# Regrouped job rounds for the second projection pass over groups 2 and 3 (`visit` in `phase_as`)

A Trainium2 kernel in Tile, reviewed for correctness before it was run.

## The reference

~~~python
import jax, jax.numpy as jnp
from jax import lax
import numpy as np
D_MODEL = 1024
BATCH = 1
SEQ = 2048
DEPTH = 1
HEAD_DIM = 64
RWKV_HEADS = 8
RWKV_WIDTH = RWKV_HEADS * HEAD_DIM
DECAY_LORA = 32
AAA_LORA = 32
ATTN_HEADS = 8
ATTN_WIDTH = ATTN_HEADS * HEAD_DIM
MIX_WIDTH = RWKV_WIDTH + ATTN_WIDTH
Q_RANK = 256
KV_RANK = 128
IDX_HEADS = 4
IDX_DIM = 64
TOPK_MAX = 256
Q_BLOCK = 128
NORM_EPS = 1e-6
LN_EPS = 1e-5
GN_EPS = 64e-5
SHIFT_SIZES = [RWKV_WIDTH, RWKV_WIDTH, RWKV_WIDTH, DECAY_LORA, AAA_LORA]
SHIFT_COLS = sum(SHIFT_SIZES)
IN_SIZES = [SHIFT_COLS, RWKV_WIDTH, Q_RANK, KV_RANK, IDX_DIM, IDX_HEADS, ATTN_WIDTH]
IN_COLS = sum(IN_SIZES)
SHIFT_SPLITS = np.cumsum(SHIFT_SIZES)[:-1].tolist()
IN_SPLITS = np.cumsum(IN_SIZES)[:-1].tolist()
kernel_name = "hymba_rwkv7_dsa_hybrid"
def rmsnorm(x, g):
    xf = x.astype(jnp.float32)
    y = xf * lax.rsqrt(jnp.mean(xf * xf, axis=-1, keepdims=True) + NORM_EPS)
    return (y * g.astype(jnp.float32)).astype(x.dtype)
def layernorm(x, g, b):
    xf = x.astype(jnp.float32)
    mu = jnp.mean(xf, axis=-1, keepdims=True)
    var = jnp.mean(jnp.square(xf - mu), axis=-1, keepdims=True)
    y = (xf - mu) * lax.rsqrt(var + LN_EPS)
    return (y * g.astype(jnp.float32) + b.astype(jnp.float32)).astype(x.dtype)
def rwkv7_scan(r, decay, k, v, kk, a):
    B, T, H, D = r.shape
    tm = lambda t: jnp.moveaxis(t, 1, 0)
    def step(S, inp):
        r_t, w_t, k_t, v_t, kk_t, a_t = inp
        sa = jnp.einsum('bhij,bhj->bhi', S, -kk_t)
        S = (S * w_t[:, :, None, :]
             + sa[..., None] * (kk_t * a_t)[:, :, None, :]
             + v_t[..., None] * k_t[:, :, None, :])
        return S, jnp.einsum('bhij,bhj->bhi', S, r_t)
    S0 = jnp.zeros((B, H, D, D), jnp.float32)
    _, y = lax.scan(step, S0, (tm(r), tm(decay), tm(k), tm(v), tm(kk), tm(a)))
    return jnp.moveaxis(y, 0, 1)
def rwkv7_branch(p_shift, gate, mu_shift, w0, w_up, a0, a_up, k_k, k_a, r_k, gn_g, gn_b):
    B, T, _ = p_shift.shape
    f32 = jnp.float32
    prev = jnp.pad(p_shift, ((0, 0), (1, 0), (0, 0)))[:, :-1]
    xs = p_shift + (prev - p_shift) * mu_shift
    r, k, v, wd, ad = jnp.split(xs, SHIFT_SPLITS, axis=-1)
    wlog = -jax.nn.softplus(-(w0 + jnp.tanh(wd) @ w_up)) - 0.5
    decay = jnp.exp(-jnp.exp(wlog.astype(f32)))
    a = jax.nn.sigmoid((a0 + ad @ a_up).astype(f32))
    heads = lambda t: t.astype(f32).reshape(B, T, RWKV_HEADS, HEAD_DIM)
    r, k, v, a, decay = heads(r), heads(k), heads(v), heads(a), heads(decay)
    kk = k * k_k.astype(f32)
    kk = kk / jnp.maximum(jnp.sqrt(jnp.sum(kk * kk, axis=-1, keepdims=True)), 1e-12)
    k = k * (1.0 + (a - 1.0) * k_a.astype(f32))
    y = rwkv7_scan(r, decay, k, v, kk, a)
    mu = jnp.mean(y, axis=-1, keepdims=True)
    var = jnp.mean(jnp.square(y - mu), axis=-1, keepdims=True)
    y = (y - mu) * lax.rsqrt(var + GN_EPS) * gn_g.astype(f32) + gn_b.astype(f32)
    y = y + jnp.sum(r * k * r_k.astype(f32), axis=-1, keepdims=True) * v
    y = y.reshape(B, T, RWKV_WIDTH).astype(gate.dtype)
    return y * jax.nn.silu(gate)
def dsa_branch(q_down, kv_down, k_idx_raw, w_idx, gate, q_norm_g, kv_norm_g,
               w_uq, w_uk, w_uv, w_qidx, kidx_g, kidx_b):
    B, T, _ = q_down.shape
    f32 = jnp.float32
    c_q = rmsnorm(q_down, q_norm_g)
    c_kv = rmsnorm(kv_down, kv_norm_g)
    q = (c_q @ w_uq).reshape(B, T, ATTN_HEADS, HEAD_DIM)
    q_abs = jnp.einsum('bthd,hrd->bthr', q, w_uk) * (HEAD_DIM ** -0.5)
    q_idx = (c_q @ w_qidx).reshape(B, T, IDX_HEADS, IDX_DIM)
    k_idx = layernorm(k_idx_raw, kidx_g, kidx_b).astype(f32)
    w_i = w_idx * (IDX_HEADS ** -0.5)
    topk = min(TOPK_MAX, T // 4)
    nb = T // Q_BLOCK
    blocks = lambda t: jnp.moveaxis(t.reshape(B, nb, Q_BLOCK, *t.shape[2:]), 1, 0)
    key_pos = jnp.arange(T)
    def attend(args):
        qa, qi, wi, t0 = args
        q_pos = t0 + jnp.arange(Q_BLOCK)
        causal = key_pos[None, :] <= q_pos[:, None]
        logits = jnp.einsum('bqhd,bsd->bqhs', qi.astype(f32), k_idx)
        score = jnp.einsum('bqh,bqhs->bqs', wi.astype(f32), jax.nn.relu(logits))
        score = jnp.where(causal[None], score, -jnp.inf)
        _, idx = lax.top_k(score, topk)
        c_sel = jax.vmap(lambda c, i: c[i])(c_kv, idx).astype(f32)
        valid = idx <= q_pos[None, :, None]
        s = jnp.einsum('bqhr,bqkr->bhqk', qa.astype(f32), c_sel)
        s = jnp.where(valid[:, None], s, -jnp.inf)
        p = jax.nn.softmax(s, axis=-1)
        return jnp.einsum('bhqk,bqkr->bqhr', p, c_sel)
    o_lat = lax.map(attend, (blocks(q_abs), blocks(q_idx), blocks(w_i), jnp.arange(nb) * Q_BLOCK))
    o_lat = jnp.moveaxis(o_lat, 0, 1).reshape(B, T, ATTN_HEADS, KV_RANK).astype(gate.dtype)
    o = jnp.einsum('bthr,hrd->bthd', o_lat, w_uv).reshape(B, T, ATTN_WIDTH)
    return o * jax.nn.silu(gate)
def hybrid_layer(x, norm_g, w_in, mu_shift, w0, w_up, a0, a_up, k_k, k_a, r_k, gn_g, gn_b,
                 q_norm_g, kv_norm_g, w_uq, w_uk, w_uv, w_qidx, kidx_g, kidx_b, w_out):
    xn = rmsnorm(x, norm_g)
    p = xn @ w_in
    p_shift, g_rwkv, q_down, kv_down, k_idx_raw, w_idx, g_attn = jnp.split(p, IN_SPLITS, axis=-1)
    y_rwkv = rwkv7_branch(p_shift, g_rwkv, mu_shift, w0, w_up, a0, a_up, k_k, k_a, r_k, gn_g, gn_b)
    y_attn = dsa_branch(q_down, kv_down, k_idx_raw, w_idx, g_attn, q_norm_g, kv_norm_g,
                        w_uq, w_uk, w_uv, w_qidx, kidx_g, kidx_b)
    y = jnp.concatenate([y_rwkv, y_attn], axis=-1) @ w_out
    return x + y
def setup_inputs(seed: int = 0) -> dict:
    key = jax.random.key(seed)
    ks = jax.random.split(key, 24)
    L = DEPTH
    f32 = jnp.float32
    nrm = lambda k, shape, scale: scale * jax.random.normal(k, shape, f32)
    gain = lambda k, shape: 1.0 + 0.05 * jax.random.normal(k, shape, f32)
    hd = (L, RWKV_HEADS, HEAD_DIM)
    return {
        "x": nrm(ks[0], (BATCH, SEQ, D_MODEL), 1.0),
        "norm_g": gain(ks[1], (L, D_MODEL)),
        "w_in": nrm(ks[2], (L, D_MODEL, IN_COLS), D_MODEL ** -0.5),
        "mu_shift": jax.random.uniform(ks[3], (L, SHIFT_COLS), f32),
        "w0": jax.random.uniform(ks[4], (L, RWKV_WIDTH), f32, -2.0, 2.0),
        "w_up": nrm(ks[5], (L, DECAY_LORA, RWKV_WIDTH), 0.5 * DECAY_LORA ** -0.5),
        "a0": nrm(ks[6], (L, RWKV_WIDTH), 0.5),
        "a_up": nrm(ks[7], (L, AAA_LORA, RWKV_WIDTH), 0.5 * AAA_LORA ** -0.5),
        "k_k": 0.85 + 0.05 * jax.random.normal(ks[8], hd, f32),
        "k_a": gain(ks[9], hd),
        "r_k": nrm(ks[10], hd, 0.1),
        "gn_g": gain(ks[11], hd),
        "gn_b": nrm(ks[12], hd, 0.02),
        "q_norm_g": gain(ks[13], (L, Q_RANK)),
        "kv_norm_g": gain(ks[14], (L, KV_RANK)),
        "w_uq": nrm(ks[15], (L, Q_RANK, ATTN_WIDTH), Q_RANK ** -0.5),
        "w_uk": nrm(ks[16], (L, ATTN_HEADS, KV_RANK, HEAD_DIM), KV_RANK ** -0.5),
        "w_uv": nrm(ks[17], (L, ATTN_HEADS, KV_RANK, HEAD_DIM), KV_RANK ** -0.5),
        "w_qidx": nrm(ks[18], (L, Q_RANK, IDX_HEADS * IDX_DIM), Q_RANK ** -0.5),
        "kidx_g": gain(ks[19], (L, IDX_DIM)),
        "kidx_b": nrm(ks[20], (L, IDX_DIM), 0.02),
        "w_out": nrm(ks[21], (L, MIX_WIDTH, D_MODEL), MIX_WIDTH ** -0.5),
        "final_g": gain(ks[22], (D_MODEL,)),
    }
def reference(x, norm_g, w_in, mu_shift, w0, w_up, a0, a_up, k_k, k_a, r_k, gn_g, gn_b,
              q_norm_g, kv_norm_g, w_uq, w_uk, w_uv, w_qidx, kidx_g, kidx_b, w_out, final_g):
    for l in range(DEPTH):
        x = hybrid_layer(x, norm_g[l], w_in[l], mu_shift[l], w0[l], w_up[l], a0[l], a_up[l],
                         k_k[l], k_a[l], r_k[l], gn_g[l], gn_b[l], q_norm_g[l], kv_norm_g[l],
                         w_uq[l], w_uk[l], w_uv[l], w_qidx[l], kidx_g[l], kidx_b[l], w_out[l])
    return rmsnorm(x, final_g)
_drawn_inputs = setup_inputs
def setup_inputs(seed=0):
    import zlib
    import numpy as np
    out = dict(_drawn_inputs(seed))
    spreads = {}
    factors = {'k_k': 200.0,
     'gn_g': 9.408,
     'gn_b': 24.479,
     'q_norm_g': 6.994,
     'kv_norm_g': 8.0,
     'kidx_g': 7.665,
     'kidx_b': 8.0,
     'w_up': 2.828,
     'k_a': 2.845,
     'r_k': 2.78}
    for name, (base, spread) in spreads.items():
        noise = np.random.default_rng([zlib.crc32(name.encode()), seed]).standard_normal(out[name].shape)
        drawn = base * np.exp(spread * noise) if base else spread * noise
        out[name] = __import__('jax').numpy.asarray(drawn.astype(out[name].dtype))
    for name, factor in factors.items():
        out[name] = (out[name] * factor).astype(out[name].dtype)
    return out
~~~

## The kernel before

This version deadlocked:

~~~text
DeadlockException: Deadlock detected!
Tile wraw_1193_6714 (needed by I-6715, InstDMACopy from kernel.py::450) is waiting for a slot of tag 'wraw' of pool 'pX' (bufs=1); all of that tag's slots are held by wraw_1190_6708.
Tile m1_1156_6532 (needed by I-6533, InstTensorCopy from kernel.py::496) is waiting for a slot of tag 'm1' of pool 'pX' (bufs=1); all of that tag's slots are held by m1_1113_6293.
Tile wh_1191_6710 (needed by I-6712, InstActivation from kernel.py::453) is waiting for a slot of tag 'wh' of pool 'pX' (bufs=3); all of that tag's slots are held by wh_1033_5880, wh_1145_6480, wh_1148_6486.
Tile rs_1106_6249 (needed by I-6250, InstTensorTensor from kernel.py::109) is waiting for a slot of tag 'rs' of pool 'pX' (bufs=2); all of that tag's slots are held by rs_1061_6026, rs_1085_6137.
Tile t2_1112_6288 (needed by I-6290, InstTensorTensor from kernel.py::530) is waiting for a slot of tag 't2' of pool 'pX' (bufs=6); all of that tag's slots are held by t2_1057_6015, t2_1081_6124, t2_1088_6170, t2_1089_6171, t2_1102_6236, t2_1111_6287.
Tile tr_1153_6522 (needed by I-6523, InstMatmult from kernel.py::650) is waiting for a slot of tag 'tr' of pool 'pXp' (bufs=2); all of that tag's slots are held by tr_1110_6283, tr_1151_6515.
Tile pm_1170_6599 (needed by I-6600, InstMatmult from kernel.py::490) is waiting for a slot of tag 'pm' of pool 'pXp' (bufs=3); all of that tag's slots are held by pm_1107_6251, pm_1150_6490, pm_1158_6539.
[cut]
~~~

Parts that the change does not touch are left out, as marked.

~~~python
from contextlib import ExitStack, contextmanager
import concourse.bass as bass
import concourse.tile as tile
from concourse import mybir
from concourse._compat import with_exitstack
F32 = mybir.dt.float32
F32R = mybir.dt.float32r
BF16 = mybir.dt.bfloat16
I32 = mybir.dt.int32
U16 = mybir.dt.uint16
F16 = mybir.dt.float16
AF = mybir.ActivationFunctionType
OP = mybir.AluOpType
AX = mybir.AxisListType
PSUM = bass.MemoryType.PSUM
T = 2048
D = 1024
NB = 16
NG = 4
KD = 8
HD = 64
NP = 4
TOPK = 256.0
BIG = 2.0 ** 100
STEPS = 12
LOW = -3.0e38
DEC = 0.6065306597126334
C_R, C_K, C_V, C_WD, C_GR, C_QD, C_KV, C_KI, C_WI, C_GA = (
    0, 512, 1024, 1536, 1600, 2112, 2368, 2496, 2560, 2564)
@with_exitstack
def kernel_body(ctx: ExitStack, tc: tile.TileContext, x, norm_g, w_in, mu_shift, w0, w_up, a0, a_up,
# ... lines 32 to 34 left out
    V, S, G, PE = nc.vector, nc.scalar, nc.gpsimd, nc.tensor
# ... lines 36 to 40 left out
    consts = ctx.enter_context(tc.tile_pool(name="consts", bufs=1))
    def const(shape, dt, name):
        return consts.tile(shape, dt, name=name, tag=name)
# ... lines 44 to 117 left out
    def pools(stack, name, side):
        return (stack.enter_context(tc.tile_pool(name=name, bufs=1, side=side, reuse_waits="tile")),
                stack.enter_context(tc.tile_pool(name=name + "p", bufs=1, side=side, space=PSUM, reuse_waits="tile")))
    with ExitStack() as left, ExitStack() as right:
# ... lines 122 to 136 left out
        rows = env["ps"].tile([128, 512], F32, name="rows", tag="po", bufs=3)
# ... lines 138 to 144 left out
    if dbg:
        for n in dbg:
            v = locals().get(n)
            for i, t in enumerate(v if isinstance(v, list) else [v]):
# ... lines 149 to 152 left out
                o = nc.dram_tensor(f"dbg_{n}_{i}", list(t.shape), t.dtype, kind="ExternalOutput").ap()
# ... lines 154 to 157 left out
def picker(e, tls, KI, wi_a, wi_s, fast, spare=None):
# ... lines 159 to 179 left out
    def queries(j):
# ... lines 181 to 187 left out
        for hp in range(2):
            pq = e.pss.tile([128, 2, 256], F32, name=nm("lg"), tag="lg", bufs=2)
# ... lines 190 to 200 left out
    def scores(b, qh, ql):
# ... lines 202 to 204 left out
        for c0 in range(0, n, 512):
            w = min(512, n - c0)
            wp = max(w, 256)
            for h in range(4):
                lg = e.pss.tile([128, 512], F32, name=nm("lg"), tag="lg", bufs=2)
# ... lines 210 to 231 left out
    def quick(b, xs, on_act):
        n = (b + 1) * 128
        TE = G if on_act else V
# ... lines 235 to 387 left out
def again(env):
    e = NS(env)
    with ExitStack() as st:
        e.ps_, e.pss = e.pools(st, "pS", "left")
        def tls(shape, dt, tag, bufs=1):
            return e.ps_.tile(shape, dt, name=e.nm(tag), tag=tag, bufs=bufs)
        KI = tls([128, T], F32R, "KI")
# ... lines 395 to 407 left out
def phase_as(env):
# ... lines 409 to 412 left out
    def tl(shape, dt, tag, bufs=1):
        return pa.tile(shape, dt, name=nm(tag), tag=tag, bufs=bufs)
    def pst(shape, tag, bufs=1):
        return ps.tile(shape, F32, name=nm(tag), tag=tag, bufs=bufs)
    def t2(dt=F32):
        return tl([128, 512], dt, "t2", 6)
    def tls(shape, dt, tag, bufs=1):
        return e.ps_.tile(shape, dt, name=nm(tag), tag=tag, bufs=bufs)
    gb = tl([128, D], F32, "gb")
    dma(gb, bass.AP(tensor=e.norm_g.tensor, offset=e.norm_g.offset, ap=[[0, 128], [1, D]]))
    KI = tls([128, T], F32R, "KI")
# ... lines 424 to 455 left out
    XH, XL = {}, {}
# ... lines 457 to 553 left out
    def index_group(g, t, qr):
# ... lines 555 to 558 left out
        rsq = row_rsqrt(sqs, 1, 1.0 / 256, 1e-6)
        pt = pst([128, 4, 64], "tr", 2)
        for k in range(4):
            PE.transpose(pt[:, k], t[0:64, k * 128:(k + 1) * 128], ident[0:64, 0:64])
        kn = t2().rearrange("p (a b c) -> p a b c", a=4, b=2)
        st = tl([128, 4, 6], F32, "bst", 2)
        mv = tl([128, 4, 2], F32, "bmv", 2)
        rs = tl([128, 4], F32, "brs", 2)
        for k in range(4):
            V.bn_stats(st[:, k], pt[:, k])
            V.bn_aggr(mv[:, k], st[:, k])
        ve = tl([128, 4], F32, "bve", 2)
        V.tensor_scalar(ve, mv[:, :, 1], 1e-5, None, op0=OP.add)
        rpow(rs, ve)
        for k in range(4):
            V.tensor_scalar(kn[:, k], pt[:, k][:, None, :].to_broadcast([128, 2, 64]),
                            mv[:, k, 0:1], rs[:, k:k + 1], op0=OP.subtract, op1=OP.mult)
        pk = pst([128, 512], "tr", 2)
        for k in range(4):
            PE.transpose(pk[:, k * 128:(k + 1) * 128], kn[:, k].rearrange("p a b -> p (a b)"), ident)
        kf = t2()
        V.tensor_scalar(kf, pk, e.kig, e.kib, op0=OP.mult, op1=OP.add)
        sl = slice(g * 512, g * 512 + 512)
        S.activation(KI[:, sl], kf, AF.Copy)
        V.tensor_tensor(KI[64:128, sl], kf[64:128], f32(KI)[64:128, sl], op=OP.subtract)
        pt = pst([128, 4, 4], "sm", 1)
        for k in range(4):
            PE.transpose(pt[:, k], t[64:68, k * 128:(k + 1) * 128], ident[64:68, 64:68])
        S.activation(wi_a[:, 4 * g:4 * g + 4], pt, AF.Abs, scale=0.5)
        S.activation(wi_s[:, 4 * g:4 * g + 4], pt, AF.Sign)
        pb = row_spread(rsq, 1)
        ch = tls([128, 2, 512], F32R, "qh")
        cl = tls([128, 2, 512], F32R, "ql")
        for j in range(2):
            V.scalar_tensor_tensor(qr[j], qr[j], e.qgc[:, j:j + 1], pb, op0=OP.mult, op1=OP.mult)
            split(qr[j], ch[:, j], cl[:, j])
        dma(e.d_cq[0][:, :, sl], f32(ch))
        dma(e.d_cq[1][:, :, sl], f32(cl))
        for p in range(NP):
            pq = pst([128, 512], "pm", 3)
            cs = slice(p * 128, p * 128 + 128)
            for j in range(2):
                PE.matmul(pq, uq[0][:, j, cs], ch[:, j], start=j == 0, stop=False)
                PE.matmul(pq, uq[0][:, j, cs], cl[:, j], start=False, stop=False)
                PE.matmul(pq, uq[1][:, j, cs], ch[:, j], start=False, stop=j == 1)
            split_store(pq, e.d_q, (slice(None), p, sl))
    def lora(pm, g):
        xs = shift(pm, 12, e.mu_w, e.om_w)
        for r0 in (0, 64):
            S.activation(xs[r0:r0 + 32], xs[r0:r0 + 32], AF.Tanh)
        wh = tl([128, 512], F32R, "lh", 1)
        wl = tl([128, 512], F32R, "ll", 1)
        S.activation(wh, xs, AF.Copy)
        V.tensor_tensor(wl, xs, f32(wh), op=OP.subtract)
        def part(p, which, bias, dst):
            def finish():
                pl = pst([128, 512], "tr", 2)
                sl = slice(p * 128, p * 128 + 128)
                PE.matmul(pl, w2s[:, which, sl], wh, start=True, stop=False)
                PE.matmul(pl, w2s[:, which, sl], wl, start=False, stop=True)
                at = t2()
                S.activation(at, pl, AF.Sigmoid, bias=bias[:, p:p + 1])
                dma(dst[p][:, g * 512:g * 512 + 512], at)
            return finish
        return [part(p, *x) for p in range(NP) for x in ((1, e.a0c, e.d_a), (0, e.w0c, e.d_sw))]
    ukv = {}
    def latent_weights():
        raw = tl([128, KD, 128], F32, "wraw", 1).rearrange("p a b -> p (a b)").rearrange("p (a b) -> p a b", a=2)
        dma(raw[:, 0].rearrange("p (h d) -> p h d", h=8), e.w_uk[0].rearrange("h r d -> r h d"))
        dma(raw[:, 1].rearrange("p (h d) -> p h d", h=8), e.w_uv[0].rearrange("h r d -> r h d"))
        for i, n in enumerate(("wh", "wl")):
            ukv[i] = tl([128, KD, 128], F32R, n, 3).rearrange("p a b -> p (a b)").rearrange("p (a b) -> p a b", a=2)
        split(raw, ukv[0], ukv[1])
    def latent(pm, g):
        t = t2()
        S.activation(t, pm, AF.Copy)
        sq = t2()
        S.activation(sq, t, AF.Square)
        rs = row_rsqrt([sq], 1, 1.0 / 128, 1e-6)
        parts = []
        wh, wl = ukv[0], ukv[1]
        def norm():
            pb = row_spread(rs, 1)
            V.scalar_tensor_tensor(t, t, e.kvgc, pb, op0=OP.mult, op1=OP.mult)
            parts.extend((t2(F32R), t2(F32R)))
            split(t, *parts)
        def keys_of(p):
            def job():
                h, l = parts
                pk = pst([128, 512], "tr", 2)
                ws = slice(p * 128, p * 128 + 128)
                PE.matmul(pk, wh[:, 0, ws], h, start=True, stop=False)
                PE.matmul(pk, wh[:, 0, ws], l, start=False, stop=False)
                PE.matmul(pk, wl[:, 0, ws], h, start=False, stop=True)
                split_store(pk, e.d_kt, (slice(None), p, slice(g * 512, g * 512 + 512)))
            return job
        def values_of(k):
            def job():
                h, l = parts
                pv = pst([128, 512], "tr", 2)
                ts = slice(k * 128, k * 128 + 128)
                PE.matmul(pv, h[:, ts], wh[:, 1], start=True, stop=False)
                PE.matmul(pv, l[:, ts], wh[:, 1], start=False, stop=False)
                PE.matmul(pv, h[:, ts], wl[:, 1], start=False, stop=True)
                v = t2()
                V.tensor_copy(v, pv)
                dma(e.d_vt[:, 4 * g + k], v.rearrange("p (a b) -> p a b", a=NP))
            return job
        return [norm] + [f(i) for i in range(4) for f in (keys_of, values_of)]
    def keys(p):
        def job(pm, g):
            gsl = slice(g * 512, g * 512 + 512)
            ks = shift(pm, 4 + p, e.mu_r[:, 4 + p:5 + p], e.om_r[:, 4 + p:5 + p])
            dma(e.d_k[p][:, gsl], ks)
            sq = t2()
            S.activation(sq, ks, AF.Square, scale=e.kkc[:, p:p + 1])
            rs = row_rsqrt([sq], 2, None, None, floor=1e-24)
            def finish():
                pb = row_spread(rs, 2)
                kk = t2()
                V.scalar_tensor_tensor(kk, ks, e.kkc[:, p:p + 1], pb, op0=OP.mult, op1=OP.mult)
                dma(e.d_kk[p][:, gsl], kk)
            return finish
        return job
    def shifted(p, blk, dst):
        def job(pm, g):
            xs = shift(pm, blk + p, e.mu_r[:, blk + p:blk + p + 1], e.om_r[:, blk + p:blk + p + 1])
            dma(dst[p][:, g * 512:g * 512 + 512], xs)
        return job
    def gate(p, dst):
        def job(pm, g):
            sg = t2()
            S.activation(sg, pm, AF.Silu)
            dma(dst[p][:, g * 512:g * 512 + 512], sg)
        return job
    jobs = dict(kv=([(0, C_KV, 128)], latent), lora=([(0, C_WD, 64), (64, C_WD, 64)], lora))
    for p in range(NP):
        c = p * 128
        jobs.update({f"r{p}": ([(0, C_R + c, 128)], shifted(p, 0, e.d_r)), f"gr{p}": ([(0, C_GR + c, 128)], gate(p, e.d_gr)),
                     f"k{p}": ([(0, C_K + c, 128)], keys(p)), f"v{p}": ([(0, C_V + c, 128)], shifted(p, 8, e.d_v)),
                     f"ga{p}": ([(0, C_GA + c, 128)], gate(p, e.d_ga))})
    def visit(gs, rounds, nxt=()):
        late = []
        for i, names in enumerate(rounds):
            some = [(load_w(jobs[n][0]), jobs[n][1]) for n in names.split()]
            if "kv" in names.split():
                latent_weights()
            for gi, g in enumerate(gs):
                for w, job in some:
                    pm = proj(w, g)
                    for _ in range(2):
                        if late:
                            late.pop(0)()
                    f = job(pm, g)
                    if f:
                        late += f if isinstance(f, list) else [f]
                if i == len(rounds) - 1:
                    while late:
                        late.pop(0)()
                    if nxt:
                        x_again(nxt[gi])
            yield
    def index_weights():
        raws = tls([128, 2, KD, 128], F32, "xm", 1)
        ws = [load_w([(0, C_KI, 64), (64, C_WI, 4)], pad=True)]
        if not hasattr(e, "kig"):
            e.__dict__.update(e.vectors())
            env.update(e.__dict__)
        return ws + [load_w([(0, C_QD + j * 128, 128)], raw=raws[:, j]) for j in range(2)]
    def mix(main, other, skip):
        for i, _ in enumerate(main):
            if i not in skip:
                next(other, None)
    def gates(gs, rounds):
        for names in rounds:
            some = [(load_w(jobs[n][0]), jobs[n][1]) for n in names.split()]
            for g in gs:
                for w, job in some:
                    job(proj(w, g), g)
    order = (2, 3, 0, 1)
    x_group(2)
    ws = index_weights()
    query_weights()
    x_group(3)
    for i, g in enumerate(order):
        t, qr = index_proj(g, ws)
        index_group(g, t, qr)
        if i < 2:
            x_group(order[i + 2])
    lora_weights()
    stored = dma(e.d_ki, f32(KI))
    with tc.issue_after(stored.ins):
        dma(e.d_wo, e.w_out[0].rearrange("(m p) d -> p m d", p=128))
    dma(e.d_wi, wi)
    setup_s()
    shares = choose((7, 6, 5, 4, 3, 1, 2))
    for _ in range(2):
        next(shares)
    mix(visit((0, 1), ["r0 gr0 k0", "lora v0 ga0", "kv r1", "gr1 k1", "v1 ga1", "r2 gr2", "k2 v2", "ga2 r3", "gr3 k3",
                       "v3 ga3"], (2, 3)), shares, (3, 6))
    mix(visit((2, 3), ["r0 k0", "lora v0", "kv r1", "k1 v1", "r2 k2", "v2 r3", "k3 v3"]), shares, (2, 4, 6))
    for _ in shares:
        pass
def phase_r(env):
    e = NS(env)
    nc, tc, pa, ps, dma, V, S, G, PE, f32, rpow, nm, ident = (
        e.nc, e.tc, e.pr, e.psr, e.dma, e.V, e.S, e.G, e.PE, e.f32, e.rpow, e.nm, e.ident)
    C = 64
    NC = 4
    W = 2 * C
    NU = 2 * NC
    HALF = (slice(0, 64), slice(64, 128))
    Q = [slice(32 * q, 32 * q + 32) for q in range(4)]
    ORDER = mybir.DependencyInfo(mybir.DependencyClass.NoSync, mybir.DependencyReason.DATA)
    def tl(shape, dt, tag, bufs=1):
        return pa.tile(shape, dt, name=nm(tag), tag=tag, bufs=bufs)
    def pst(shape, tag, bufs=1):
        return ps.tile(shape, F32, name=nm(tag), tag=tag, bufs=bufs)
    restart = tl([128, NC, C], F32, "restart")
    V.memset(restart, 1.0)
    V.memset(restart[:, :, 0:1], 0.0)
    mask = tl([128, 2, 2, C], F32, "mask")
    V.memset(mask, 1.0)
    for i in range(2):
        V.memset(mask[HALF[i], i, 0], -1.0)
        V.memset(mask[64 * i:64 * i + 32, i, 0, 32:64], 1.0)
        for hs in HALF:
            for m, op in ((0, OP.is_gt), (1, OP.is_ge)):
                G.affine_select(mask[hs, i, m], mask[hs, i, m], pattern=[[1, C]], base=0, channel_multiplier=-1,
                                compare_op=op, fill=0.0)
    hsum = tl([128, 2, 64], F32, "hsum")
    V.memset(hsum, 0.0)
    for h in range(2):
        V.memset(hsum[HALF[h], h], 1.0)
    SB = []
    for j in range(2):
        SB.append(tl([128, 2, 2, 2, 64], F32, f"S{j}"))
        G.memset(SB[j], 0.0)
    fl = lambda t: t.rearrange("p a b -> p (a b)")
    def prep(tq, i, eC, scaled_after):
        sl = slice(tq * W, tq * W + W)
        u = NS(dict(ps=(i, 2 + i), sl=sl, i=i))
        ld = tl([128, 5, NC, C], F32, "ld", 2)
        u.vt = tl([128, 2, C + W], F32, "vt", 4)
        dma(ld.rearrange("p q (g o) c -> p q g (o c)", g=2),
            e.d_rw.rearrange("p q (g i) t -> p q g i t", i=2)[:, :, :, i, sl])
        v = e.d_v4.rearrange("p (g i) t -> p g i t", i=2)[:, :, i]
        if tq:
            dma(u.vt, v[:, :, tq * W - C:tq * W + W])
        else:
            dma(u.vt[:, :, C:], v[:, :, sl])
        if not tq:
            G.memset(u.vt[:, :, 0:C], 0.0)
        sw, kk, a, r, k = (ld[:, n] for n in range(5))
        u.r = r
        half = [slice(2 * g, 2 * g + 2) for g in range(2)]
        L = tl([128, NC, C], F32, "L")
        V.tensor_tensor_scan(fl(L), fl(restart), fl(sw), 0.0, OP.mult, OP.add)
        eL = eLs[i]
        S.activation(eL[:, :, 1:], L, AF.Exp, scale=-DEC)
        S.activation(L, L, AF.Exp, scale=DEC)
        u.eC = eC[:, i]
        S.activation(u.eC, eL[:, :, C], AF.Copy)
        u.X = tl([128, NC, 2, C], F32, "X", 6)
        u.BK = tl([128, NC, 2, C], F32, "BK", 4)
        bp, kp = u.BK[:, :, i], u.BK[:, :, 1 - i]
        V.tensor_tensor(bp, kk, a, op=OP.mult)
        ka = tl([128, NC, C], F32, "ka")
        for p, hf in zip(u.ps, half):
            V.tensor_scalar(ka[:, hf], a[:, hf], e.kac[:, p:p + 1], e.oka[:, p:p + 1], op0=OP.mult, op1=OP.add)
        V.tensor_tensor(k, k, ka, op=OP.mult)
        V.tensor_tensor(kp, k, L, op=OP.mult)
        V.tensor_tensor(bp, bp, L, op=OP.mult)
        V.tensor_tensor(u.X[:, :, 0], kk, eL[:, :, 0:C], op=OP.mult)
        V.tensor_tensor(u.X[:, :, 1], r, eL[:, :, 1:], op=OP.mult)
        u.E = tl([128, 2, NC, 2 * C], F32, "E", 6)
        mk = mask[:, i].rearrange("p a b -> p (a b)")[:, None, :].to_broadcast([128, NC, 2 * C])
        pe = [pst([128, NC, 2 * C], "rp", 2) for h in range(2)]
        for c in range(NC):
            for h in range(2):
                PE.matmul(pe[h][:, c], u.BK[HALF[h], c].rearrange("p a b -> p (a b)"),
                          u.X[HALF[h], c].rearrange("p a b -> p (a b)"), start=True, stop=True)
        for h in range(2):
            V.tensor_tensor(u.E[:, h], pe[h], mk, op=OP.mult)
        for p, hf in zip(u.ps, half):
            V.scalar_tensor_tensor(r[:, hf], r[:, hf], e.rkc[:, p:p + 1], k[:, hf], op0=OP.mult, op1=OP.mult)
        pb = pst([128, 2, W], "rp", 2)
        PE.matmul(fl(pb), fl(hsum), fl(u.r), start=True, stop=True)
        u.bv = tl([128, 2, W], F32, "bv", 8)
        V.tensor_tensor(u.bv, pb, u.vt[:, :, C:], op=OP.mult)
        bk = u.BK.rearrange("p c a b -> p c (a b)")
        with tc.issue_after(scaled_after):
            G.tensor_tensor(bk, bk, u.eC[:, :, None].to_broadcast([128, NC, 2 * C]), op=OP.mult)
        return u
    def prep2(u):
        u.BT = tl([128, NC, 128], F32, "BT", 4)
        u.SV = tl([128, NC, 128], F32, "SV", 4)
        pt = pst([128, NC, 128], "rp", 2)
        for c in range(NC):
            PE.transpose(pt[:, c], u.BK[:, c].rearrange("p a b -> p (a b)"), ident)
        S.activation(u.BT, pt, AF.Copy)
        pt = pst([128, NC, 128], "rp", 2)
        for c in range(NC):
            g, o = divmod(c, 2)
            if u.i:
                PE.transpose(pt[0:64, c], u.vt[:, g, (o + 1) * C:(o + 2) * C], ident)
            else:
                PE.transpose(pt[:, c], u.vt[:, g, o * C:o * C + 128], ident)
        hs = HALF[1 - u.i]
        S.activation(u.SV[hs], pt[hs], AF.Copy)
    def systems(us):
        du = e.dram([2, 2, NU, 32, 32], F32, nm("du"))
        A = tl([128, 32, 32], F32, "A")
        for i, u in enumerate(us):
            for k in range(2):
                ps_ = slice(64 * i + k * 32, 64 * i + k * 32 + 32)
                dma(du[i, k].rearrange("u s t -> s u t"),
                    u.E[ps_, :, :, k * 32:k * 32 + 32].rearrange("s h c t -> s (h c) t"))
        dma(A.rearrange("l s t -> l (s t)"),
            du.rearrange("i k u s t -> (i k u) (s t)")[None].to_broadcast([4, 32, 1024]))
        return A
    def inverse(A):
        dx = e.dram([2, 2, NU, 32, 32], F32, nm("dx"))
        Xr = tl([128, 8, 32], F32, "Xr")
        G.memset(Xr, 0.0)
        for j in range(4):
            G.memset(Xr.rearrange("p i t -> p (i t)")[32 * j:32 * j + 32, j:256:36], 1.0)
        tmp = tl([128, 8, 32], F32, "Xtmp")
        for s in range(31):
            m, w = s // 4 + 1, 31 - s
            G.tensor_tensor(tmp[:, :m, :w], Xr[:, :m, s:s + 1].to_broadcast([128, m, w]),
                            A[:, s:s + 1, s + 1:].to_broadcast([128, m, w]), op=OP.mult)
            m_ = G.tensor_tensor(Xr[:, :m, s + 1:], Xr[:, :m, s + 1:], tmp[:, :m, :w], op=OP.add)
        dma(dx.rearrange("i k u (r j) t -> j (i k u) r t", j=4), Xr)
        TT = tl([128, NU, 32], F32, "TT", 2)
        for i in range(2):
            for k in range(2):
                dma(TT[Q[2 * i + k]], dx[i, k].rearrange("u s t -> s u t"))
        return TT, m_.ins
    def chain(us, TT, eC, y, n, o):
        j = (2 * n + o) % 2
        S0, S1 = SB[j], SB[1 - j]
        slots = [(i, g, h) for g in range(2) for h in range(2) for i in range(2)]
        def read(plane, pr):
            first = {}
            for g, i in ((0, 0), (0, 1), (1, 0), (1, 1)):
                m = PE.matmul(pr[HALF[i], g], us[i].X[:, 2 * g + o, plane], fl(S0[:, i, g]),
                              start=i not in first, stop=False, skip_group_check=True)
                if i in first:
                    tc.add_manual_dep(m.ins, first[i].ins.name, ORDER, reason="first of its half")
                else:
                    first[i] = m
            for i, g, h in slots:
                rows = slice(0, 128) if plane else HALF[1 - i]
                m = PE.matmul(pr[HALF[i], g, HALF[h]], us[i].E[rows, h, 2 * g + o, plane * C:plane * C + C],
                              us[i].SV[rows, 2 * g + o, HALF[h]], start=False, stop=True, skip_group_check=True)
                tc.add_manual_dep(m.ins, first[i].ins.name, ORDER, reason="first of its half")
            return pr
        def solve(k):
            for i, g, h in slots:
                r = Q[2 * i + k]
                PE.matmul(pz[r, g, HALF[h]], TT[r, h * NC + 2 * g + o], R[r, g, HALF[h]], start=True, stop=True,
                          skip_group_check=True)
            for i, u in enumerate(us):
                r = Q[2 * i + k]
                S.activation(u.SV[r, o::2], pz[r], AF.Copy, scale=-1.0)
        R = tl([128, 2, 128], F32, "R")
        both = pst([128, 2, 2, 128], "ch", 1)
        pr, pz = read(0, both[:, 0]), both[:, 1]
        S.activation(R, pr, AF.Copy)
        SP = tl([128, 2, 2, 64], F32, "SP")
        for h in range(2):
            V.tensor_tensor(SP[HALF[h]], S0[HALF[h], :, :, h],
                            eC[HALF[h]].rearrange("p i (g o) -> p i g o", o=2)[:, :, :, o:o + 1].to_broadcast([64, 2, 2, 64]),
                            op=OP.mult)
        solve(0)
        for i, g, h in slots:
            c = 2 * g + o
            PE.matmul(pr[Q[2 * i + 1], g, HALF[h]], us[i].E[Q[2 * i], h, c, 32:64], us[i].SV[Q[2 * i], c, HALF[h]],
                      start=False, stop=True, skip_group_check=True)
        for i in range(2):
            S.activation(R[Q[2 * i + 1]], pr[Q[2 * i + 1]], AF.Copy)
        solve(1)
        pS = pst([128, 2, 2, 64], "ch", 1)
        for i, g, h in slots:
            PE.matmul(pS[HALF[h], i, g], us[i].BT[:, 2 * g + o, HALF[h]], us[i].SV[:, 2 * g + o, HALF[h]],
                      start=True, stop=True)
        for h in range(2):
            m = V.tensor_tensor(S1[HALF[h], :, :, h], pS[HALF[h]], SP[HALF[h]], op=OP.add)
        S.activation(y[:, o::2], read(1, pst([128, 2, 128], "rp", 2)), AF.Copy)
        return m.ins
    def tail_norm(y):
        yv = y.rearrange("t c (h i) -> t (c h) i", h=2)
        st = tl([128, 3, NU], F32, "gst", 2)
        V.tensor_reduce(st[:, 0], yv, axis=AX.X, op=OP.add)
        V.tensor_scalar(st[:, 0], st[:, 0], 1.0 / 64, None, op0=OP.mult)
        bc = lambda a: a[:, :, None].to_broadcast([128, NU, 64])
        V.tensor_tensor(yv, yv, bc(st[:, 0]), op=OP.subtract)
        sq = tl([128, NU, 64], F32, "ysq")
        S.activation(sq, yv, AF.Square)
        V.tensor_reduce(st[:, 1], sq, axis=AX.X, op=OP.add)
# ... lines 960 to 981 left out
    N = T // W
# ... lines 983 to 1030 left out
def phase_t(env):
# ... lines 1032 to 1034 left out
    C = 512
    HALF = (slice(0, 64), slice(64, 128))
    def tl(shape, dt, tag, bufs=1):
        return pa.tile(shape, dt, name=nm(tag), tag=tag, bufs=bufs)
    def pst(shape, tag, bufs=1):
        return ps.tile(shape, F32, name=nm(tag), tag=tag, bufs=bufs)
# ... lines 1041 to 1046 left out
    KT, VT, Q, MK, GA = {}, {}, {}, {}, {}
# ... lines 1048 to 1161 left out
def phase_w(env, behind={}):
# ... lines 1163 to 1165 left out
    def tl(shape, dt, tag, bufs=1):
        return pa.tile(shape, dt, name=nm(tag), tag=tag, bufs=bufs)
    def pst(shape, tag, bufs=1):
        return ps.tile(shape, F32, name=nm(tag), tag=tag, bufs=bufs)
# ... lines 1170 to 1204 left out
_INS = ['x', 'norm_g', 'w_in', 'mu_shift', 'w0', 'w_up', 'a0', 'a_up', 'k_k', 'k_a', 'r_k', 'gn_g', 'gn_b',
        'q_norm_g', 'kv_norm_g', 'w_uq', 'w_uk', 'w_uv', 'w_qidx', 'kidx_g', 'kidx_b', 'w_out', 'final_g']
_OUTS = [((1, 2048, 1024), 'float32')]
def kernel(**inputs):
# ... lines 1209 to 1215 left out
    for name in _INS:
        a = _np.ascontiguousarray(inputs[name])
        arrays[f"in_{name}_dram"] = a
        args.append(nc.dram_tensor(f"in_{name}_dram", a.shape, _mybir.dt.from_np(a.dtype), kind="ExternalInput").ap())
    for i, (shape, dtype) in enumerate(_OUTS):
        dt = _mybir.dt.from_np(_np.dtype(dtype))
        args.append(nc.dram_tensor(f"out_{i}_dram", shape, dt, kind="ExternalOutput").ap())
# ... lines 1223 to 1227 left out
~~~

## The change

The second `visit` pass projects r, k, v, the low-rank decay/gate inputs and the latent keys and values for token groups 2 and 3. Its work is spread over seven rounds, with deferred finishing jobs popped two per projection. The previous grouping ran out of tile slots, so the rounds are regrouped. `lora` now shares a three-weight round with `v0 r1`, so more of its tail drains before `kv`. The key jobs `k1`, `k2`, `k3` move to new partners, while the number of rounds and the `skip` points stay as they were.

~~~diff
--- before.py
+++ after.py
@@ -755,9 +755,9 @@
     for _ in range(2):
         next(shares)
     mix(visit((0, 1), ["r0 gr0 k0", "lora v0 ga0", "kv r1", "gr1 k1", "v1 ga1", "r2 gr2", "k2 v2", "ga2 r3", "gr3 k3",
                        "v3 ga3"], (2, 3)), shares, (3, 6))
-    mix(visit((2, 3), ["r0 k0", "lora v0", "kv r1", "k1 v1", "r2 k2", "v2 r3", "k3 v3"]), shares, (2, 4, 6))
+    mix(visit((2, 3), ["r0 k0", "lora v0 r1", "kv v1", "k1 r2", "k2 v2", "r3 k3", "v3"]), shares, (2, 4, 6))
     for _ in shares:
         pass
 def phase_r(env):
     e = NS(env)
~~~

## The check

The check is the build for the chip, then a run in the instruction-level simulator with its race detector on. The run must end, and the outputs must be finite and agree with the reference within bounds. The ways it can end:

A. it passes
B. a data race: two accesses to the same memory (SBUF, PSUM or DRAM) that nothing orders, a PSUM bank conflict among them
C. a semaphore race: a wait that different increments can meet, or an increment or clear that is not ordered with a wait and can change what the wait sees
D. deadlock or hang: instructions wait on each other for ever, whether the build finds the cycle, the simulator stops, or the run times out
E. NaN or inf turns up in an output or on the way
F. wrong values: finite, but they differ from the reference by more than the check allows
G. a read of memory that was never written or still holds another tile's data, or an access out of bounds
H. the build refuses the kernel: no space, an operand or instruction that the hardware rules do not allow, or a check of the builder such as low-precision accumulation
I. the chip stops the program with an error

## The review, before the run

**Coverage.** The new list still holds r0–r3, k0–k3, v0–v3, `lora` and `kv` once each. It has seven rounds, so `skip` `(2, 4, 6)` keeps its meaning. No shape, dtype, address or arithmetic changes, so the risk lies in slot lifetimes.

**Weights (`wh`/`wl`, 3 slots).** `lora v0 r1` takes three. `kv v1` plus `latent_weights()` takes three after those are released. Later rounds take at most two beside `ukv`. Safe.

**`lh`/`ll` (1 slot).** `lora` of group 3 is traced with two group-2 parts still queued. The next projection pops both, and they need only `tr` and `t2`. The first visit has the same shape. Safe.

**Deferred queue.** Call group 2 A and group 3 B. Each projection pops two jobs before its own job runs.
- After `lora v0 r1`, 6 parts are left.
- `kv v1`: A kv 4+9=13, A v1 11, B kv 9+9=18, B v1 16. The last step pops norm A and key job A0.
- `k1 r2`: A k1 14+1, A r2 13, B k1 11+1, B r2 10. The last step pops A's final value job and norm B.
- Entering `k2 v2`, the queue is kB0 vB0 kB1 vB1 kB2 vB2 kB3 vB3, then the finishes of k1 A and k1 B.

**`t2` (6 slots), round `k1 r2`.** At B k1 the long-lived tiles are latent B's `t`, A's two `parts`, and `ks` of k1 A and k1 B, which makes five. `sq` takes the sixth and is freed once its row sums are taken. A's last `values_of` then uses one slot and frees A's parts, and norm B takes those two. This is tight but it moves.

**`rs` (2 slots), same round.** k1 B's `rs` waits for latent B's, which norm B releases in the next pop. The waiting value appears to sit in a small SBUF tile rather than in PSUM, so norm B is not blocked.

**`t2`, round `k2 v2`: least trust.** After norm B, four slots are held:
- B's two `parts`, until vB3;
- `ks` of k1 A and of k1 B, until their `finish` runs `V.scalar_tensor_tensor(kk, ks, ...)`.

A k2 pops kB0 and vB0, which fit in the two free slots. Then `keys(2)` runs and its `ks` is held for its own deferred `finish`. That makes five held; `sq` comes and goes.

A v2 next pops kB1. Its `split_store` needs two `t2` tiles alive together, a high part and a residual computed from it. The earlier deadlock report shows this pair: t2_1111 held while t2_1112 waits at a TensorTensor, after three matmuls into tr_1110. The high part takes slot six and the residual finds none.

Nothing can free a slot:
- B's parts need vB1 to vB3, whose `t2` tiles come later in the tag's order.
- k1 A and k1 B need `kk = t2()` in their finishes, which are queued behind all B jobs.
- k2 A's finish is later still. Its `rs` also waits, because both `rs` slots belong to k1 A and k1 B.

Tiles of one tag are first written in code order, so reordering other ready work cannot let a `kk` overtake the residual.

The earlier deadlock had the same count: latent B's `t`, A's parts and two `ks` made five, plus one half of a split. The regrouping cures that spot and rebuilds the count one round later. The first visit escapes because `v1 ga1` and `r2 gr2` lie between k1 and k2. Those rounds drain B's jobs and both k1 finishes before `k2 v2`.

**Other faults.** Ordering comes from Tile and no access pattern is edited, so races, uninitialised reads, numerics and operand legality are unaffected by this diff. The build should stop on the slot cycle before any of them could show.

Chances: A 4%, B 1%, C 0.5%, D 91%, E 0.5%, F 1%, G 0.5%, H 1%, I 0.5%.

Forecast: D

## The result

The version deadlocked.

~~~text
DeadlockException: Deadlock detected!
Tile m1_1195_6745 (needed by I-6746, InstTensorCopy from kernel.py::496) is waiting for a slot of tag 'm1' of pool 'pX' (bufs=1); all of that tag's slots are held by m1_1187_6696.
Tile rs_1180_6652 (needed by I-6653, InstTensorTensor from kernel.py::109) is waiting for a slot of tag 'rs' of pool 'pX' (bufs=2); all of that tag's slots are held by rs_1105_6244, rs_1125_6353.
Tile t2_1184_6684 (needed by I-6686, InstTensorTensor from kernel.py::530) is waiting for a slot of tag 't2' of pool 'pX' (bufs=6); all of that tag's slots are held by t2_1101_6231, t2_1121_6340, t2_1130_6393, t2_1131_6394, t2_1176_6639, t2_1183_6683.
Tile tr_1190_6728 (needed by I-6729, InstMatmult from kernel.py::650) is waiting for a slot of tag 'tr' of pool 'pXp' (bufs=2); all of that tag's slots are held by tr_1182_6679, tr_1185_6689.
Tile pm_1215_6824 (needed by I-6825, InstMatmult from kernel.py::490) is waiting for a slot of tag 'pm' of pool 'pXp' (bufs=3); all of that tag's slots are held by pm_1181_6654, pm_1189_6703, pm_1201_6763.
Tile wh_1274_7166 (needed by I-7168, InstActivation from kernel.py::453) is waiting for a slot of tag 'wh' of pool 'pX' (bufs=3); all of that tag's slots are held by wh_1050_5974, wh_1210_6814, wh_1213_6820.
If the tiles on a line above must be live at the same time, raise bufs= for their tag or give some of them another tag.
  line 1223, in kernel: with _tile.TileContext(nc, schedule_with_timeline_sim=True) as tc:
~~~

## The repair

A later version passed the same check. Against the failing version:

~~~diff
--- before.py
+++ after.py
@@ -734,35 +734,40 @@
             some = [(load_w(jobs[n][0]), jobs[n][1]) for n in names.split()]
             for g in gs:
                 for w, job in some:
                     job(proj(w, g), g)
     order = (2, 3, 0, 1)
     x_group(2)
     ws = index_weights()
     query_weights()
     x_group(3)
-    for i, g in enumerate(order):
+    for g in order[:2]:
         t, qr = index_proj(g, ws)
         index_group(g, t, qr)
-        if i < 2:
-            x_group(order[i + 2])
+    gates(order[:2], ["gr0 ga0 gr1", "ga1 gr2", "ga2 gr3 ga3"])
+    ws = index_weights()
+    for g in order[2:]:
+        x_group(g)
+    for g in order[2:]:
+        t, qr = index_proj(g, ws)
+        index_group(g, t, qr)
     lora_weights()
     stored = dma(e.d_ki, f32(KI))
     with tc.issue_after(stored.ins):
         dma(e.d_wo, e.w_out[0].rearrange("(m p) d -> p m d", p=128))
     dma(e.d_wi, wi)
     setup_s()
     shares = choose((7, 6, 5, 4, 3, 1, 2))
     for _ in range(2):
         next(shares)
     mix(visit((0, 1), ["r0 gr0 k0", "lora v0 ga0", "kv r1", "gr1 k1", "v1 ga1", "r2 gr2", "k2 v2", "ga2 r3", "gr3 k3",
                        "v3 ga3"], (2, 3)), shares, (3, 6))
-    mix(visit((2, 3), ["r0 k0", "lora v0 r1", "kv v1", "k1 r2", "k2 v2", "r3 k3", "v3"]), shares, (2, 4, 6))
+    mix(visit((2, 3), ["r0 k0", "lora v0 r1", "kv r2", "r3 v1", "v2 v3", "k1 k2", "k3"]), shares, (2, 4, 6))
     for _ in shares:
         pass
 def phase_r(env):
     e = NS(env)
     nc, tc, pa, ps, dma, V, S, G, PE, f32, rpow, nm, ident = (
         e.nc, e.tc, e.pr, e.psr, e.dma, e.V, e.S, e.G, e.PE, e.f32, e.rpow, e.nm, e.ident)
     C = 64
     NC = 4
     W = 2 * C
~~~

## Which parts matter

Each of these was run through the same check:

- only the part of the repair at lines 743 to 747 (from `for i, g in enumerate(order):`) of the failing version: deadlocked, as before
- only the part of the repair at lines 759 to 759 (from `mix(visit((2, 3), ["r0 k0", "lora v0 r1", "kv v1", "k1 r2", "k2 v2", "`) of the failing version: produced NaN or inf ("NonfiniteError: d_ga_62 has 16384 nan elements, 100%")

## Why

**The cause is the round list of the second `visit`.** `"kv v1", "k1 r2", "k2 v2"` lets the k1 and k2 jobs start while latent jobs still head the `late` queue. Tag `t2` has six slots (`tl([128, 512], dt, "t2", 6)`), and the order needs seven at the split where it stops, and eight by key job 3.

**Queue.** Group 2 is A and group 3 is B. Each projection pops two jobs.
- Six lora parts are left on entering `"kv v1"`, and sixteen jobs on leaving it.
- `"k1 r2"` pops the rest of A's latent jobs and B's `norm`. That leaves B's eight key and value jobs, then the finishes of k1 A and k1 B.
- In `"k2 v2"`, A's k2 pops key and value job 0. A's v2 then pops key job 1, which must split its result.

**Live tiles at that split.** These are `ks` of k1 A, `ks` of k1 B, B's two `parts`, `ks` of k2 A, the high part and the residual: seven.

**The names agree.** The helpers left out are taken as one number for a projection, two for a shift or a `split_store`, three for `load_w`, one for `row_spread`, and `rs` four after its `t` or `ks`.
- From `wh_1050` (latent weights), the count gives 1101 as `ks` of k1 A, 1121 as `ks` of k1 B, and 1130 and 1131 as B's `parts`.
- From `pm_1181` (A v2): `tr_1182`, `t2_1183`, `t2_1184` are key job 1; `tr_1185` is value job 1; `m1_1187` is A v2's shift.
- Then `pm_1189` is B k2, `tr_1190` is key job 2, and `m1_1195` is B k2's shift. `pm_1201` is B v2, `wh_1210` and `wh_1213` are weights of `"r3 k3"`, and `pm_1215` is A r3.

**The cycle.** `t2_1184` comes after all six holders in code order. The releases of the first five come later still, each behind a later `t2` tile.
- The `parts` wait for value job 3.
- k1 A and k1 B are freed by `kk = t2()`, popped only after A r3's projection. k2 A is freed later again.
- `t2_1183` appears to wait for its own residual; line 530 is left out.

First writes within a tag follow code order, so no `kk` can overtake. `tr_1190`, `m1_1195`, `pm_1215` and `wh_1274` queue up behind this. `rs_1180`, of k2 A, waits because both `rs` slots belong to k1 A and k1 B.

**What removes it.** The line-759 list, `"kv r2", "r3 v1", "v2 v3", "k1 k2", "k3"`, does. `"r3 v1"` pops the rest of A's latent jobs and B's `norm`, and `"v2 v3"` pops B's other eight. The queue is empty before k1 starts, and each later key finish goes at the next projection or the end drain. In code order, no `ks` after k0 is live together with latent tiles. This is a cure: no buffer count changes. With this line alone, the check reached a NaN instead of the deadlock.

**The other part, lines 743 to 747, has nothing to do with the deadlock.** Alone it deadlocked as before. It repairs a second fault, already in the version before. The first `visit` computes `gr` and `ga` only for groups 0 and 1, the second list has neither, and `gates` is defined but called nowhere in the printed code. The repair adds `gates(order[:2], ...)` for groups 2 and 3. That fits `d_ga_62 has 16384 nan elements, 100%` when it is absent.

The second `index_weights()` is plausibly needed because `load_w` in `gates` reuses the three `wh` slots. The moved `x_group` calls plausibly keep groups 2 and 3 resident. Neither was run separately.

**Not settled.** The reader of `d_ga_62` is in lines left out. Raising `t2` above six, as the tool suggests, was not run. The space for it is not shown, and it would leave the gates unwritten.

## On a chip

The build stopped, so there was no program to run; a schedule with this cycle would hang, since "Debugging Trainium Hangs" in the Trainium skill lists an unsatisfiable set of waits as a cause of kernel hangs. The unwritten gates of groups 2 and 3 would presumably make a chip read whatever those DRAM bytes held, which rests on the printed code and the NaN run; nothing shown covers a chip run of either fault.

## The review in hindsight

The forecast and the place were right. The deciding step was running the `late` queue round by round and then listing the live `t2` tiles at A v2's first pop. The review named the two `ks` of k1, B's `parts`, `ks` of k2 A and the split's high part, with the residual waiting. The message lists six held tiles that count out to these, with `rs_1180` blocked as predicted. Its reading of the earlier deadlock also fits those names: `t2_1057` as latent B's `t`, 1088 and 1089 as A's `parts`.

There is one gap, though both sentences quoted here hold for the diff. "**Coverage.** The new list still holds r0–r3, k0–k3, v0–v3, `lora` and `kv` once each" compares the list only with its predecessor, and "uninitialised reads ... are unaffected by this diff" closes the matter. Whether every `gr` and `ga` job runs for groups 2 and 3 was not asked. The printed lines show the first `visit` takes groups `(0, 1)`, the second list has no gates, and `gates` has no printed caller. This did not change the first failure, but it was the next one.

## What to carry to other kernels

When a change reorders jobs that defer their ends to a queue, simulate the queue and list every tile of each tag that is live at each pop, including both halves of a split. A tile freed only by a later first write of its own tag counts as held throughout. Where slots are short, consider letting one family of deferred jobs drain before the next starts, as the repair does with the latent jobs before k1, then recount; and check separately that every output slice has a writer for every group: clearing the deadlock alone here exposed a NaN.
